# A change to a kernel

A Trainium2 kernel in raw Bass. Each change is traced through the code before it is run; then its result is given, and at the end why.

## The inputs

From the reference program:

~~~python
D_MODEL = 2048
BATCH = 1
SEQ = 256
DEPTH = 1
HEAD_DIM = 128
MOBA_HEADS = D_MODEL // (2 * HEAD_DIM)
MOBA_BLOCK = 256
MOBA_TOPK = 3
MOBA_Q_CHUNK = 64
DIFF_HEADS = D_MODEL // (4 * HEAD_DIM)
DIFF_V_DIM = 2 * HEAD_DIM
DIFF_Q_BLOCK = 128
ROT_DIM = HEAD_DIM // 4
ROPE_THETA = 500000.0
D_FF = 4 * D_MODEL
PLE_DIM = 256
NORM_EPS = 1e-6
MOBA_WIDTH = MOBA_HEADS * HEAD_DIM
DIFF_QK_WIDTH = DIFF_HEADS * 2 * HEAD_DIM
DIFF_V_WIDTH = DIFF_HEADS * DIFF_V_DIM
IN_WIDTH = 3 * MOBA_WIDTH + 2 * DIFF_QK_WIDTH + DIFF_V_WIDTH + 2 * D_MODEL
F32 = jnp.float32
D_MIX = D_MODEL
MLSTM_HEADS = 4
MLSTM_HEAD_DIM = (D_MIX // 2) // MLSTM_HEADS
MLSTM_WIDTH = MLSTM_HEADS * MLSTM_HEAD_DIM
MLSTM_CHUNK = 64
FOX_HEADS = 8
FOX_HEAD_DIM = (D_MIX - MLSTM_WIDTH) // FOX_HEADS
FOX_WIDTH = FOX_HEADS * FOX_HEAD_DIM
FOX_BLOCK = 128
D_FF_2 = ((8 * D_MODEL // 3 + 255) // 256) * 256
CONV_WIDTH = 3
EPS = 1e-6
IN_TOTAL = sum(IN_SIZES)
_drawn_inputs = setup_inputs
def setup_inputs(seed=0):
    out = dict(first_inputs(seed))
    for name, value in second_inputs(seed + 1).items():
        if name != "x":
            out[name + "_2"] = value
    return out
def setup_inputs(seed=0):
    import zlib
    import numpy as np
    out = dict(_drawn_inputs(seed))
    spreads = {}
    factors = {'diff_subln_g': 3.875,
     'g_mix_post': 4.005,
     'g_mlp_pre': 4.309,
     'g_mlp_post': 5.126,
     'g_ple_pre': 8.0,
     'g_ple_post': 5.414,
     'mix_norm_g_2': 6.448,
     'mlstm_out_g_2': 47.173,
     'fox_q_g_2': 8.0,
     'fox_k_g_2': 8.0,
     'ffn_norm_g_2': 6.694,
     'conv_b_2': 8.0,
     'ple_norm_g_2': 64.0,
     'p_2': 2.802,
     'w_ple_gate_2': 4.215,
     'w_ple_proj_2': 2.804}
    for name, (base, spread) in spreads.items():
        noise = np.random.default_rng([zlib.crc32(name.encode()), seed]).standard_normal(out[name].shape)
        drawn = base * np.exp(spread * noise) if base else spread * noise
        out[name] = __import__('jax').numpy.asarray(drawn.astype(out[name].dtype))
    for name, factor in factors.items():
        out[name] = (out[name] * factor).astype(out[name].dtype)
    return out
~~~

## The kernel

This version passes the check below. Parts that the changes do not touch are left out, as marked.

~~~python
from contextlib import ExitStack
import numpy as np
import concourse.bass as bass
from concourse import mybir
F32 = mybir.dt.float32
F32R = mybir.dt.float32r
ALU = mybir.AluOpType
ACT = mybir.ActivationFunctionType
P = 128
TOK = 256
DM = 2048
KT = DM // P
COL = 256
WIDE = 512
RING = 4
# ... lines 16 to 18 left out
FF2 = 5632
# ... lines 20 to 57 left out
G0, U0, WIDE0 = {}, {}, {}
# ... lines 59 to 65 left out
class At:
    def __init__(self, name, i=0, per_g=0, per_u=0, g=0, u=0, w=0, outer_turn=0, outer_units=0, outer_cross=0):
        self.g, self.u = G0[name] + g, U0[name] + u
        self.turn = i * (per_g // RING) + outer_turn
        self.units = i * per_u + outer_units
        self.cross = self.u - WIDE0[name] - w
        self.cross_units = i * per_u + outer_cross
    def halves(self, m):
        return 2 * self.g + m + 2 * RING * self.turn
    def unit(self, u):
        return self.u + u + self.units
    def crossed(self, u):
        return self.cross + u + self.cross_units
def at_triple(name, i, w):
    return At(name, g=8 * i, u=3 * i, w=w)
class Chain:
    def __init__(self, sem):
        self.sem, self.n, self.dyn = sem, 0, 0
# ... lines 84 to 88 left out
def loop(eng, chain, count, steps, body, start=0):
    first, outer = chain.n, chain.dyn
# ... lines 91 to 112 left out
def two_blocks(nc, a, out):
# ... lines 114 to 116 left out
    def sem(name):
        return ctx.enter_context(nc.semaphore(name))
# ... lines 119 to 121 left out
    X1 = sb("X1", [P, KT, 2, TOK], F32R)
    X2 = sb("X2", [P, KT, 2, TOK], F32R)
    G = sb("G", [P, KT, TOK])
    E = sb("E", [P, KT, TOK])
# ... lines 126 to 143 left out
    G_tok, E_tok = (b[:, :, :].rearrange("p k t -> p (k t)").rearrange("p (q d) -> p q d", q=2) for b in (G, E))
    t_tok = t[:, :, :, :].rearrange("p a b c -> p (a b c)").rearrange("p (q c) -> p q c", q=2)
    t_flat, cross_flat = (b[:, :, :, :].rearrange("p a b c -> p (a b c)") for b in (t, cross))
    cross_tok = cross_flat.rearrange("p (q c) -> p q c", q=2)
    G_flat = G[:, :, :].rearrange("p k t -> p (k t)")
    a_moved, g_moved = G_flat[:, 0:1024], G_flat[:, 1024:2048]
    conv, gelu = (G_flat[:, c:c + 1024].rearrange("p (k t) -> p k t", k=4) for c in (2048, 3072))
    def by_blocks(row):
        return row.rearrange("p (t b i) -> p b t i", t=4, b=4)
    def by_features(moved):
        return moved.rearrange("p (g t j) -> p t g j", g=8, t=4)
    def in_groups(tiles):
        return tiles.rearrange("p t (g j) -> p t g j", g=8)
# ... lines 157 to 172 left out
    G_MAX, G_DECAY = G[:, 0:4, :], G[:, 8:16, :]
    def const(name, rows=P):
# ... lines 175 to 189 left out
    def vec(name, k):
        c = col[name]
        return cols[:, bass.ds(c + k, 1)]
    raw_landed = [sem(f"raw_landed{k}") for k in range(RING)]
    const_landed, cols_landed, p_landed = (sem(n) for n in ("const_landed", "cols_landed", "p_landed"))
    first_half_landed, h_landed = [sem(f"first_half_landed{k}") for k in range(2)], sem("h_landed")
    x_landed = [sem(f"x_landed{c}") for c in range(4)]
    squares, x_squared = sem("squares"), sem("x_squared")
    x_sum_ready, col_turned = sem("x_sum_ready"), sem("col_turned")
    gain_row_landed, gain_used = [sem(f"gain_row_landed{k}") for k in range(2)], sem("gain_used")
    diag_ready, row_done, row_ready = sem("diag_ready"), sem("row_done"), sem("row_ready")
    gate_w_landed = sem("gate_w_landed")
    pair_used = sem("pair_used")
    hi_done, lo_done, half_used = sem("hi_done"), sem("lo_done"), sem("half_used")
    cross_done, evac_done = sem("cross_done"), sem("evac_done")
    x_turned, eps_ready, zeros_ready = sem("x_turned"), sem("eps_ready"), sem("zeros_ready")
    p_hi, p_ready = sem("p_hi"), sem("p_ready")
    lam_parts, lam_summed, lam_exps = (sem(n) for n in ("lam_parts", "lam_summed", "lam_exps"))
    sums_done, root_done, norm_done = sem("sums_done"), sem("root_done"), sem("norm_done")
    tile_made, tile_summed, tile_sums, tile_root, tile_norm, tile_h = (
        sem(n) for n in ("tile_made", "tile_summed", "tile_sums", "tile_root", "tile_norm", "tile_h"))
    h_ready = sem("h_ready")
    x1_hi, x1_ready = sem("x1_hi"), sem("x1_ready")
    rope_done = sem("rope_done")
    scores_done, logits_done, exp_done, probs_ready = (sem(n) for n in ("scores_done", "logits_done", "exp_done", "probs_ready"))
    probs_turned, pt_ready, pv_done = sem("probs_turned"), sem("pt_ready"), sem("pv_done")
    o_scaled, o_squares, o_turned, o_root, o_gated, o_hi, o_ready = (sem(n) for n in ("o_scaled", "o_squares", "o_turned", "o_root", "o_gated", "o_hi", "o_ready"))
    sig_done, gated, ple_gated, out_ready = (sem(n) for n in ("sig_done", "gated", "ple_gated", "out_ready"))
    conv_done, hid_done, hid_hi, hid_ready = (sem(n) for n in ("conv_done", "hid_done", "hid_hi", "hid_ready"))
    max_rows_left, decay_rows_left = (sem(n) for n in ("max_rows_left", "decay_rows_left"))
    max_rows_landed, decay_rows_landed = (sem(n) for n in ("max_rows_landed", "decay_rows_landed"))
    gates, gate_split_hi, gate_split_lo = sem("gates"), sem("gate_split_hi"), sem("gate_split_lo")
    wt_arg, wt_done, pt_gated, den_ready = (sem(n) for n in ("wt_arg", "wt_done", "pt_gated", "den_ready"))
    qk_squares, qk_root, qk_normed, qk_turned, q_ready, k_ready = (
        sem(n) for n in ("qk_squares", "qk_root", "qk_normed", "qk_turned", "q_ready", "k_ready"))
    tokens_kept, blocks_made, padded = (sem(n) for n in ("tokens_kept", "blocks_made", "padded"))
    moved_by_sp, moved_by_pool = sem("moved_by_sp"), sem("moved_by_pool")
    out_landed = sem("out_landed")
    ple_left, ple_back = sem("ple_left"), sem("ple_back")
    act_steps, dve_steps, pool_steps = sem("act_steps"), sem("dve_steps"), sem("pool_steps")
    def plan(units):
        rows = []
        for u, (form, op, k0, counts) in enumerate(units):
            for q, n in enumerate(counts):
                rows.append((u, form, op, k0 + sum(counts[:q]), n, q == 0, q == len(counts) - 1))
        return rows
# ... lines 236 to 242 left out
    GATE_BY_ROWS = [(m // 2 % 2, "wide", X1, 4 * (m // 4) + 2 * (m % 2), 2, m in (0, 2), m in (13, 15)) for m in range(16)]
    OUT2 = DOWN = plan([wide2, wide2])
    DOWN3 = [(m // 4 % 2, "wide", X2, 2 * (m % 4), 2, m % 4 == 0, False) for m in range(8)]
    DOWN3 += [(m // 2, "wide", X2, 8 + 2 * (m % 2), 2, False, m % 2 == 1) for m in range(4)]
    DOWN3 += [(u + 2, *rest) for u, *rest in plan(2 * [("wide", X2, 0, 6 * (2,))])]
    DOWN3_ENDS = (9, 11, 17, 23)
# ... lines 249 to 269 stand in the diff
    block = ctx.enter_context(nc.Block())
    @block.sync
    def _(sp):
        def load(at, g, source):
            k = at.g + g
            if not (isinstance(at.turn, int) and k + RING * at.turn < RING):
                sp.wait_ge(lo_done, at.halves(2 * g) - 2 * RING + 2)
            tiles = source.shape[0] // P
            dst = raw[:, k % RING, :, :].rearrange("p k c -> p (k c)")[:, 0:tiles * source.shape[1]]
            sp.dma_start(dst.rearrange("p (k c) -> p k c", k=tiles),
                         source.rearrange("(k p) c -> p k c", p=P)).then_inc(raw_landed[k % RING], 16)
        def wide(at, g, w, col0, row0=0, rows=2048):
            for q in range(rows // 512):
                load(at, g + q, w[bass.ds(row0 + q * 512, 512), bass.ds(col0, WIDE)])
        def unit(at, g, w, col0, row0=0, rows=2048):
# ... lines 285 to 293 left out
        def x_chunk(c):
            sp.dma_start(G[:, 4 * c:4 * c + 4, :], a["x_t"][:, c * 1024:c * 1024 + 1024].rearrange("p (k t) -> p k t", k=4)).then_inc(x_landed[c], 16)
# ... lines 296 to 298 left out
        sp.dma_start(cols[:, :], a["columns"]).then_inc(cols_landed, 16)
# ... lines 300 to 310 left out
        sp.dma_start(con[:, :], a["constants"]).then_inc(const_landed, 16)
        wide(s, 4, w_in, 2048)
        sp.dma_start(h[:, :, :], a["x"][0].rearrange("(a p) d -> p a d", p=P)).then_inc(h_landed, 16)
        for i in range(1, 4):
            heads("moba", i, 0, 1024, 2048, 6144)
        for i in range(4):
            heads("diff", i, 3072, 4096, 5120, 6144 + 1024)
# ... lines 318 to 324 stand in the diff
                s = At(name, i, 8, 2)
                for u in range(2):
                    wide(s, 4 * u, w, i * (2 * WIDE) + u * WIDE)
            loop(sp, Chain(None), 2, 0, body)
        def proj(name, w):
# ... lines 330 to 333 left out
        def wide_and_move(at, w, col0, row0, n, dst):
            wide(at, 0, w, col0, row0, 512)
            if n is not None:
                move_blocks(sp, n, dst, (0, 1), moved_by_sp)
            wide(at, 1, w, col0, row0 + 512, 1536)
# ... lines 339 to 345 stand in the diff
                    wide_and_move(s, a["w_down"][0], (u - 4) * WIDE, b * 2048, n, t_flat)
        loop(sp, Chain(None), 4, 0, ffn1)
        w = a["w_ple_gate"][0]
        for c in range(4):
            for u in range(2):
                load(At("gate1"), 2 * c + u, w[c * 512:c * 512 + 512, u * WIDE:u * WIDE + WIDE])
# ... lines 352 to 357 left out
                unit(s, 2 * u, w_in2, c + i * COL)
        loop(sp, Chain(None), 4, 0, mlstm)
        def fox(i):
            s = At("fox", i, 12, 6)
            for q in range(2):
# ... lines 363 to 377 stand in the diff
                for n in range(4):
                    wide_and_move(At(name, g=8 * pairs + 4 * n, u=2 * pairs + n, **outer), w, n * WIDE, col0, last + n if n < 2 else None, dst(n))
            else:
                s = At(name, g=8 * pairs, u=2 * pairs)
                wide(s, 0, w, 0, col0, 512)
                move_blocks(sp, last, dst(0), (0, 1), moved_by_sp)
                wide(s, 1, w, 0, col0 + 512, 512)
                wide(s, 2, w, WIDE, col0, 1024)
# ... lines 386 to 397 stand in the diff
        for n in range(7):
            leave(n + 1, n % 2, n // 2 * 512, n // 2 * 512 + 512)
        leave(8, 1, 1536, 1792)
        leave(9, 1, 1792, 2048)
        sp.wait_ge(out_landed, 16 * 9)
    @block.gpsimd
    def _(pool):
        steps = Chain(pool_steps)
        def gain_row(j, gain):
            pool.dma_start(gain_rows[:, j % 2, :], a[gain][0][(j % 4) * WIDE:(j % 4) * WIDE + WIDE].partition_broadcast(P)).then_inc(gain_row_landed[j % 2], 16)
        pool.wait_ge(rope_done, 1)
        for j in range(2):
# ... lines 410 to 415 stand in the diff
            pool.dma_start(gate_w[:, :, c0:c0 + n], w_in2[:, src:src + n].rearrange("(k p) c -> p k c", p=P)).then_inc(gate_w_landed, 16)
        gb = a["mlstm_gate_bias_2"][0]
        for r0, n, src in ((0, 4, gb[4:8]), (4, 8, a["fox_f_bias_2"][0]), (12, 4, gb[0:4])):
            pool.dma_start(small[r0:r0 + n, 40:41], src.rearrange("(k c) -> k c", c=1)).then_inc(gate_w_landed, 16)
# ... lines 420 to 427 stand in the diff
            pool.wait_ge(gain_used, j - 5)
            gain_row(j, "g_mlp_post" if j < 8 else "g_ple_post")
        for u in range(4):
            pool.wait_ge(evac_done, U0["proj2"] + u + 1)
            pool.dma_start(ple_kept[:, u * WIDE:u * WIDE + WIDE].rearrange("(q p) c -> p q c", p=P), E_tok[:, :, u * WIDE:u * WIDE + WIDE]).then_inc(ple_left, 16)
        pool.wait_ge(gates, 12)
        pool.dma_start(gate_rows[8:16, :], GR[4:12, 4]).then_inc(decay_rows_left, 16)
        pool.wait_ge(gates, 21)
        pool.dma_start(gate_rows[0:4, :], pads[0][:, P:384]).then_inc(max_rows_left, 16)
        pool.wait_ge(max_rows_left, 16)
        pool.dma_start(G_MAX, gate_rows[0:4, :].partition_broadcast(P)).then_inc(max_rows_landed, 16)
# ... lines 439 to 449 stand in the diff
        A = nc.scalar.activation
        def hi(at, m):
            k = 2 * at.g + m + LEAD
            if isinstance(at.turn, int) and k + 8 * at.turn in (0, 2):
                act.wait_ge(first_half_landed[k // 2], 16)
            else:
                act.wait_ge(raw_landed[(k // 2) % RING], 16 * (k // 2 // RING + 1) + 16 * at.turn)
            if not (isinstance(at.turn, int) and k + 8 * at.turn < RING):
                act.wait_ge(half_used, k - RING + 1 + 8 * at.turn)
            A(split[:, k % RING, :, 0, :], raw[:, (k // 2) % RING, HALF * (k % 2):HALF * (k % 2) + HALF, :], ACT.Copy).then_inc(hi_done, 1)
        def evac(at, m, u):
            s = (at.u + u) % 2
            act.wait_ge(half_used, at.halves(m) + 1)
            A(cross[:, s], ps[:, 2 * s:2 * s + 2, TOK:512], ACT.Copy).then_inc(cross_done, 1)
        def each_half(at, rows, after, final=False, split_made=None, begun=0):
            for m, (u, form, _, _, _, _, last) in enumerate(rows):
                if m >= begun and not (final and m + LEAD >= len(rows)):
                    hi(at, m)
                if split_made:
                    split_made(m)
                if last and form != "wide":
                    evac(at, m, u)
                after(m)
        def gained_hi_tile(q):
            for pair in range(2):
                act.wait_ge(x_turned, TURNED3 + 2 * q + pair + 1)
                for kt in (2 * pair, 2 * pair + 1):
                    ins = A(X1[:, kt, 0, q * P:q * P + P], pw[:, 2 * q + pair, kt % 2 * P:kt % 2 * P + P], ACT.Copy, scale=vec("g_ple_pre", kt))
                ins.then_inc(x1_hi, 1)
        def root(k):
            act.wait_ge(sums_done, k + 1)
            A(norm_root[:, k, :], norm_ms[:, k, :], ACT.Sqrt, bias=eps_col, scale=1.0 / DM).then_inc(root_done, 1)
        def row(r, bank, dst):
            act.wait_ge(row_done, r)
            A(dst, pw[:, bank, 0:TOK], ACT.Copy).then_inc(row_ready, 1)
        def square(k, c, tokens, tiles=(0, 1)):
            for q in tiles:
                if squared(k) or c or q:
                    act.wait_ge(squares, squared(k) + 2 * c + q)
                A(junk[:, :], tokens(q), ACT.Square, accum_out=norm_sq[:, k, q, c:c + 1]).then_inc(squares, 1)
        def square_h(k, c):
            square(k, c, lambda q: h[:, q, columns(c)])
        def gained_hi(e, c, gain):
            for pair in range(2):
                act.wait_ge(x_turned, turned(e) + 2 * c + pair + 1)
                for k in range(2):
# ... lines 496 to 501 stand in the diff
        for c in range(4):
            act.wait_ge(x_landed[c], 16)
            for kt in range(4 * c, 4 * c + 4):
                ins = A(X1[:, kt, 0, :], G[:, kt, :], ACT.Copy, scale=vec("g_mix_pre", kt))
                if kt % 2:
                    ins.then_inc(x1_hi, 1)
            if c < LEAD:
                hi(At("moba"), c - LEAD)
        def set_up_steps(m):
# ... lines 511 to 513 left out
            if m == 5:
                act.wait_ge(sums_done, 1)
                A(rn[:, 0, :], pw[:, 0, 0:TOK], ACT.Sqrt, bias=eps_col, scale=1.0 / DM).then_inc(root_done, 1)
# ... lines 517 to 526 left out
        def copy_pt(k, heads, turned_probs=PT):
            for hh in range(heads):
                act.wait_ge(probs_turned, k + hh + 1)
                A(turned_probs[:, hh, :], pw[:, hh, 0:384], ACT.Copy).then_inc(pt_ready, 1)
# ... lines 531 to 534 left out
        def o_square(values, scale=(1.0, 1.0)):
# ... lines 536 to 600 left out
        def branch(n):
            s = at_triple("branch", n, 3 * n)
            def after(m):
# ... lines 604 to 608 left out
                    o_norm(3)
                if n == 0 and m == 8:
                    diff_hi(3)
                if m == 7:
                    if n:
# ... lines 614 to 624 stand in the diff
                kt = 4 * c + 2 * pair
                A(X1[:, kt:kt + 2, 0, :], pw[:, 2 * (c % 2) + pair, :].rearrange("p (k t) -> p k t", k=2), ACT.Copy).then_inc(x1_hi, 1)
        for n in range(4):
            branch(n)
        def plain(name, rows, g=0, u=0, per=(4, 2), **outer):
# ... lines 630 to 632 left out
        def embed(k, operand):
            act.wait_ge(p_landed, 16 * (k + 1))
            A(operand[:, :, 0, :], emb[k], ACT.Copy).then_inc(p_hi, 1)
        def out1(i):
            s = At("out1", i, 8, 2)
            def after(m):
# ... lines 639 to 641 left out
                if m % 8 == 7:
                    u = m // 8
                    act.wait_ge(half_used, s.halves(m) + 1)
# ... lines 645 to 649 left out
        def proj_unit(at, u, g0, banks=None):
            if u % 2 == 0:
                act.wait_ge(pair_used, g0 + u // 2 + 1)
            else:
                act.wait_ge(half_used, at.halves(u) + 1)
            act.wait_ge(evac_done, at.unit(u))
            s = (at.u + u) % 2
            A(E_tok[:, :, columns(u)], ps[:, 2 * s:2 * s + 2, :] if banks is None else banks, ACT.Copy).then_inc(evac_done, 1)
# ... lines 658 to 669 left out
        def keep_tokens(s, m, u, k, func):
            act.wait_ge(half_used, s.halves(m) + 1)
# ... lines 672 to 678 left out
        def hidden_hi(k, tiles):
            for pair in range(2):
                p0 = 2 * pair
                A(in_groups(X2[:, 4 * k + p0:4 * k + p0 + 2, 0, :]), tiles[:, p0:p0 + 2], ACT.Copy).then_inc(hid_hi, 1)
        def ffn1(b):
# ... lines 684 to 690 stand in the diff
                def after(m):
                    if first and i == 0:
                        if m == 0:
                            square_h(2, 0)
                            gained_hi(2, 3, "g_mlp_pre")
# ... lines 696 to 927 left out
        fox(0)
        fox(1)
        def out2(i):
            s = At("out2", i, 8, 2)
# ... lines 932 to 941 stand in the diff
        act.wait_ge(evac_done, U0["out2"] + 4)
        square_h(7, 3)
        def ffn2(name, b, pairs, c0):
            outer = dict(outer_turn=b * 12, outer_units=b * 12)
            def finish(i):
                act.wait_ge(hid_done, c0 + i + 1)
                hidden_hi(i, in_groups(conv))
            def up(i):
                s = At(name, i, 8, 2, **outer)
                c = c0 + i
                def after(m):
                    if c == 0:
                        if m == 0:
                            gained_hi(5, 3, "ffn_norm_g_2")
# ... lines 956 to 961 stand in the diff
                        keep_tokens(s, m, m // 8, 7, ACT.Copy)
                    if m == 12:
                        wait_for_move(act, FFN2_MOVES + 2 * c)
                        A(in_groups(a_pad[:, :, 2:TOK + 2]), by_features(a_moved), ACT.Copy).then_inc(padded, 1)
                    if m == 14:
                        act.wait_ge(conv_done, c + 1)
                        for j in range(4):
                            ins = A(gelu[:, j, :], conv[:, j, :], ACT.Gelu, bias=vec("conv_b_2", 4 * c + j))
                        ins.then_inc(sig_done, 1)
                each_half(s, UP, after)
            def down(i):
                each_half(At(name, i, 8, 2, g=8 * pairs, u=2 * pairs, **outer), DOWN, lambda m: finish(pairs - 1) if i == 0 and m == 4 else None)
            def last_down(s):
# ... lines 975 to 984 stand in the diff
            if name == "ffn2":
                down(0)
                down(1)
            else:
                last_down(At(name, g=8 * pairs, u=2 * pairs))
# ... lines 990 to 992 left out
        def last_gate(s):
# ... lines 994 to 997 left out
            A(t_tok[:, 0, :], ps[:, bank, :], ACT.Sigmoid, scale=norm_col[:, 8, 0:1]).then_inc(sig_done, 1)
            act.wait_ge(half_used, s.halves(15) + 1)
            A(t_tok[:, 1, 0:TOK], ps[:, bank + 1, 0:TOK], ACT.Sigmoid, scale=norm_col[:, 8, 1:2]).then_inc(sig_done, 1)
            A(t_tok[:, 1, TOK:512], ps[:, bank + 1, TOK:512], ACT.Sigmoid, scale=norm_col[:, 8, 1:2]).then_inc(sig_done, 1)
        def gate2(i):
            s = At("gate2", i, 8, 2)
            def after(m):
                if i == 0 and m == 1:
                    act.wait_ge(evac_done, U0["ffn2b"] + 10)
# ... lines 1007 to 1023 left out
    def _(dve):
        steps = Chain(dve_steps)
        TT, STT = nc.vector.tensor_tensor, nc.vector.scalar_tensor_tensor
        def settled():
            dve.wait_ge(dve_steps, steps.done())
        def lo(at, m):
            k = 2 * at.g + m + LEAD
            dve.wait_ge(hi_done, k + 1 + 8 * at.turn)
            TT(split[:, k % RING, :, 1, :], raw[:, (k // 2) % RING, HALF * (k % 2):HALF * (k % 2) + HALF, :],
               split[:, k % RING, :, 0, :], ALU.subtract).then_inc(lo_done, 1)
        def evac(at, u, dst):
            s = (at.u + u) % 2
            dve.wait_ge(cross_done, at.crossed(u) + 1)
            TT(dst, ps[:, 2 * s:2 * s + 2, 0:TOK], cross[:, s], ALU.add).then_inc(evac_done, 1)
        def evac_normed(at, u, dst, norm):
# ... lines 1039 to 1042 left out
            TT(dst, dst, over(norm, 2), ALU.mult).then_inc(evac_done, 1)
        def evac_tokens(at, u, k, dst):
# ... lines 1045 to 1049 left out
            nc.vector.tensor_scalar(dst[:, 1, :], dst[:, 1, :], norm_col[:, k, 1:2], None, ALU.mult).then_inc(evac_done, 1)
        def evac_values(at, u, k):
            evac_tokens(at, u, k, V)
        def gained_lo(e, c, gain):
            for pair in range(2):
                dve.wait_ge(x1_hi, made(e) + 2 * c + pair + 1)
                for k in range(2):
# ... lines 1057 to 1062 stand in the diff
            for kt in (2 * pair, 2 * pair + 1):
                ins = STT(X1[:, kt, 1, ts], pw[:, 2 * q + pair, kt % 2 * P:kt % 2 * P + P], vec("g_ple_pre", kt), X1[:, kt, 0, ts], ALU.mult, ALU.subtract)
            ins.then_inc(x1_ready, 1)
        def wide_sums(at, m, u):
            dve.wait_ge(half_used, at.halves(m) + 1)
            s = (at.u + u) % 2
            return ps[:, 2 * s:2 * s + 2, :]
        def evaced(at, u):
            dve.wait_ge(evac_done, at.unit(u) + 1)
        def each_half(at, rows, after, final=False, begun=0):
            for m in range(len(rows)):
                if m >= begun and not (final and m + LEAD >= len(rows)):
                    lo(at, m)
                after(m)
# ... lines 1077 to 1091 left out
        def add_normed_tile(c, q, done):
            STT(h[:, q, columns(c)], G_tok[:, q, columns(c)], norm_col[:, 3, q:q + 1], h[:, q, columns(c)], ALU.mult, ALU.add).then_inc(done, 1)
# ... lines 1094 to 1156 left out
        def logits(scores, k, tables, scale, probs=PR):
# ... lines 1158 to 1177 left out
        def o_scale(n, values, dst, more=None):
# ... lines 1179 to 1259 left out
        def branch(n):
            s = at_triple("branch", n, 3 * n)
            cs = columns(n)
            def after(m):
# ... lines 1264 to 1270 left out
                    diff_lo(3)
                if m == 11:
                    dve.wait_ge(evac_done, s.unit(1))
                    TT(G_tok[:, :, cs], G_tok[:, :, cs], wide_sums(s, 11, 1), ALU.mult).then_inc(evac_done, 1)
                if m == 15:
# ... lines 1276 to 1287 stand in the diff
                kt = 4 * c + 2 * pair
                TT(X1[:, kt:kt + 2, 1, :], pw[:, 2 * (c % 2) + pair, :].rearrange("p (k t) -> p k t", k=2), X1[:, kt:kt + 2, 0, :],
                   ALU.subtract).then_inc(x1_ready, 1)
        for n in range(4):
            branch(n)
        def embed(k, operand):
            dve.wait_ge(p_hi, k + 1)
            TT(operand[:, :, 1, :], emb[k], operand[:, :, 0, :], ALU.subtract).then_inc(p_ready, 1)
        def out1(i):
            s = At("out1", i, 8, 2)
            def after(m):
# ... lines 1299 to 1301 left out
                if m % 8 == 7:
# ... lines 1303 to 1308 left out
                    TT(G_tok[:, :, columns(n)], wide_sums(s, m, m // 8), row, ALU.mult).then_inc(evac_done, 1)
# ... lines 1310 to 1313 left out
        dve.wait_ge(evac_done, U0["out1"] + 4)
# ... lines 1315 to 1332 left out
        def hidden_lo(k, n, tiles):
            for pair in range(2):
                dve.wait_ge(hid_hi, n + pair + 1)
                p0 = 2 * pair
                hi_part, lo_part = (in_groups(X2[:, 4 * k + p0:4 * k + p0 + 2, part, :]) for part in range(2))
                TT(lo_part, tiles[:, p0:p0 + 2], hi_part, ALU.subtract).then_inc(hid_ready, 1)
        def ffn1(b):
            first = isinstance(b, int) and b == 0
            last = isinstance(b, int) and b == 3
            outer = dict(outer_turn=b * 8, outer_units=b * 8)
# ... lines 1343 to 1361 left out
            def down(i):
                s = At("ffn1", i, 8, 2, g=16, u=4, **outer)
                def after(m):
# ... lines 1365 to 1369 left out
                    if m % 8 == 7:
                        u = m // 8
                        dst = G_tok[:, :, columns(2 * i + u)]
# ... lines 1373 to 1474 left out
        def gate_steps(m):
# ... lines 1476 to 1495 left out
            if m == 8:
# ... lines 1497 to 1501 left out
                for k in range(8):
                    src, dst, back = pads[k % 2], pads[1 - k % 2], 1 << k
# ... lines 1504 to 1564 left out
        def fox(i):
# ... lines 1566 to 1579 left out
            def decay(q):
                for hh in range(2):
                    rows = G_DECAY[:, 2 * q + hh, :]
# ... lines 1583 to 1622 left out
        def add_h(at, m, u, n):
            cs = columns(n)
            dve.wait_ge(evac_done, at.unit(u))
            TT(h[:, :, cs], h[:, :, cs], wide_sums(at, m, u), ALU.add).then_inc(evac_done, 1)
        def out2(i):
            s = At("out2", i, 8, 2)
# ... lines 1629 to 1638 stand in the diff
        steps.step(nc.vector.memset(a_pad[:, :, 0:2], 0.0))
        def ffn2(name, b, pairs, c0):
            outer = dict(outer_turn=b * 12, outer_units=b * 12)
            def gate_hidden(i):
                c = c0 + i
                wait_for_move(dve, FFN2_MOVES + 2 * c + 1)
                dve.wait_ge(sig_done, 4 + c + 1)
                TT(in_groups(conv), by_features(g_moved), in_groups(gelu), ALU.mult).then_inc(hid_done, 1)
# ... lines 1647 to 1685 left out
            def down(i):
                s = At(name, i, 8, 2, g=8 * pairs, u=2 * pairs, **outer)
                def after(m):
                    if i == 0:
                        finish_last(m)
                    if m % 8 == 7:
                        add_h(s, m, m // 8, 2 * i + m // 8)
                each_half(s, DOWN, after)
# ... lines 1694 to 1704 stand in the diff
            if name == "ffn2":
                down(0)
                down(1)
            else:
                last_down(At(name, g=8 * pairs, u=2 * pairs))
# ... lines 1710 to 1712 left out
        def gated_tile(sig, q, c0, c1):
# ... lines 1714 to 1717 left out
            TT(h[:, q, cs], h[:, q, cs], t_tok[:, q, c0:c1], ALU.add).then_inc(out_ready, 1)
        def gate2(i):
# ... lines 1720 to 1747 left out
    def _(pe):
# ... lines 1749 to 1769 left out
        def wide_tile(banks, x, w, start, stop, tokens):
            for q in tokens:
                dst = banks[:, q, :].rearrange("p (a c) -> p a c", a=2)
# ... lines 1773 to 1777 left out
        def each_half(at, rows, ready=None, before=None, start=0, amid=None):
            for m, (u, form, op, k0, per, first, last) in list(enumerate(rows))[start:]:
                if before:
                    before(m)
                if first:
                    unit_start(at, u)
                if ready:
                    ready(m, u, k0 + per)
                pe.wait_ge(lo_done, at.halves(m) + 1)
                if amid and m >= 14:
                    blocks(at, m, u, form, op, 0, range(k0, k0 + 2), first, False)
                    amid(m)
                    blocks(at, m, u, form, op, 2, range(k0 + 2, k0 + per), False, last).then_inc(half_used, 1)
                else:
                    blocks(at, m, u, form, op, 0, range(k0, k0 + per), first, last).then_inc(half_used, 1)
        def by_tiles(at, rows, m0, before, amid=None):
# ... lines 1794 to 1819 left out
        def turn(e, c, rows=h):
            if c >= 2:
                pe.wait_ge(x1_ready, made(e) + 2 * c - 2)
            for pair in range(2):
                for k in range(2):
                    kt = 4 * c + 2 * pair + k
                    for q in range(2):
                        ins = T(pw[:, 2 * (c % 2) + pair, k * TOK + q * P:k * TOK + q * P + P], rows[:, q, kt * P:kt * P + P], ident)
                ins.then_inc(x_turned, 1)
# ... lines 1829 to 1922 left out
        def weigh_diff(j):
            pe.wait_ge(evac_done, U0["diff"] + 3 * (j - j % 2) + 3)
# ... lines 1925 to 1929 left out
        def branch(n):
            def before(m):
                if n == 0 and m == 3:
                    turn_o(2, 0, O1)
                    weigh_diff(3)
                if n == 0 and m == 8:
                    pe.wait_ge(o_ready, 11)
# ... lines 1937 to 1949 stand in the diff
        def last_mix(m):
            if m == 3:
                pe.wait_ge(gated, 4)
                turn(1, 3, G_tok)
# ... lines 1954 to 1958 left out
        def proj_unit(at, u, op, tile, banks=None):
# ... lines 1960 to 1962 left out
            if u % 2 == 0:
                pe.wait_ge(lo_done, at.halves(2 * g) + 2)
            first = blocks(at, 2 * g, u, "wide", op, u % 2, (tile,), True, False, banks=banks)
            last = blocks(at, 2 * g + 1, u, "wide", op, u % 2, (tile + 1,), False, True, banks=banks)
            if u % 2 == 0:
                last.then_inc(pair_used, 1)
            else:
                first.then_inc(half_used, 1)
                last.then_inc(half_used, 1)
# ... lines 1972 to 1978 left out
        pe.wait_ge(evac_done, U0["proj1"] + 2)
        turn_normed(2, 0, 1)
        def ffn1(b):
            outer = dict(outer_turn=b * 8, outer_units=b * 8)
# ... lines 1983 to 1985 left out
            def hidden(m, u, upto):
# ... lines 1987 to 2012 left out
        def last_turns(m):
            if m in (5, 8):
                turn_normed(3, 1, 2 + m // 8)
        at = At("gate1")
        by_tiles(at, GATE_BY_ROWS, 0, gate1_before, gate1_amid)
        each_half(at, GATE_BY_ROWS, x1_is(3), last_turns, start=4)
# ... lines 2019 to 2115 left out
        fox(1)
        def out2(i):
            s = At("out2", i, 8, 2)
            def before(m):
                if i == 0:
# ... lines 2121 to 2130 stand in the diff
        def ffn2(name, b, pairs, c0):
            outer = dict(outer_turn=b * 12, outer_units=b * 12)
            def start_up(m):
                if m == 1:
                    pe.wait_ge(evac_done, U0["out2"] + 4)
                    turn(5, 3)
            def hidden(m, u, upto):
                if u == 0:
                    pe.wait_ge(hid_ready, 32 + 2 * c0 + upto // 2)
            for i in range(pairs):
                each_half(At(name, i, 8, 2, **outer), UP, x1_is(5), start_up if c0 + i == 0 else None)
            if name == "ffn2":
# ... lines 2143 to 2154 stand in the diff
        def gate2_turn(m):
            if m == 2:
                pe.wait_ge(evac_done, U0["ffn2b"] + 10)
                turn(6, 3)
        each_half(At("gate2"), GATE, x1_is(6), gate2_turn)
# ... lines 2160 to 2179 left out
~~~

## The check

Each version is built for the chip and then run in the instruction-level simulator with its race detector on. The run must end, and the outputs must be finite and agree with the reference within bounds. A version can fail by a data race, a semaphore race, a deadlock, NaN or inf, wrong values, a read of memory that it has not written, or a refusal by the build. The simulator fills memory that was never written with NaN and refuses most reads of bytes that still belong to an earlier tile. The race detector takes semaphore waits and drains, with what follows from them, as order. Queue order serves between TensorE's matmuls and transposes, except in the row-tile case below; on another engine it does not order a compute instruction's write after an earlier compute instruction's read, whatever the distance. It also counts as data races, when nothing orders them, two engines on one PSUM bank and 32-partition quadrant, reads included; two matmuls from different row tiles of one tiling mode into one bank and quadrant; and two Pool instructions in which different Q7 cores both read or both write the same 16 partitions, the cores being counted from each operand's start partition. A wait on an engine's compute instruction covers its earlier compute instructions. Most reads of SBUF or PSUM bytes last written under another tensor's name are refused, padding included.

## Change 1, to the kernel above

~~~diff
--- before.py
+++ after.py
@@ -249,21 +249,23 @@
     FOX = plan(2 * [tokens1, tokens1, tokens1])
     def columns(n):
         return slice(n * WIDE, n * WIDE + WIDE) if isinstance(n, int) else bass.ds(n * WIDE, WIDE)
-    SHIFT = {e: 2 * (e > 2) for e in range(7)}
+    TURNED = {1: -6, 2: 2, 3: 12, 4: 20, 5: 22, 6: 24}
     def turned(e):
-        return 8 * (e - 1) + SHIFT[e]
+        return TURNED[e]
     def made(e):
-        return 8 * e + SHIFT[e]
-    TURNED3, MADE3 = 16, 24
+        return 8 * e + 2 * (e > 2)
+    TURNED3, MADE3 = 10, 24
     def squared(k):
         return 8 * (k - 1)
-    FFN2_MOVES = 16
-    def move_blocks(queue, n, dst, quadrants, moved):
+    MIX_MOVES, FFN1_MOVES, OUT2_MOVES, FFN2_MOVES, DOWN3_MOVES = 0, 3, 19, 22, 44
+    MIX_MOVED = [E[:, 4 * c:4 * c + 4, :].rearrange("p k t -> p (k t)") for c in range(3)]
+    DOWN3_ROUTES = [(cross_flat, t_flat), (a_moved, g_moved), (cross_flat, t_flat)]
+    def move_blocks(queue, n, dst, quadrants, moved, src=cross_flat):
         queue.wait_ge(blocks_made, n + 1)
         for a in quadrants:
             for b in range(4):
-                src = cross_flat[32 * a:32 * a + 32].rearrange("p (q b c) -> p q b c", q=2, b=4)[:, :, b, :]
-                queue.dma_start(dst[32 * b:32 * b + 32].rearrange("p (q a c) -> p q a c", q=2, a=4)[:, :, a, :], src).then_inc(moved, 16)
+                rows = src[32 * a:32 * a + 32].rearrange("p (q b c) -> p q b c", q=2, b=4)[:, :, b, :]
+                queue.dma_start(dst[32 * b:32 * b + 32].rearrange("p (q a c) -> p q a c", q=2, a=4)[:, :, a, :], rows).then_inc(moved, 16)
     def wait_for_move(eng, n):
         eng.wait_ge(moved_by_sp, 128 * (n + 1))
         eng.wait_ge(moved_by_pool, 128 * (n + 1))
@@ -318,7 +320,10 @@
         for n in range(4):
             s = at_triple("branch", n, 3 * n)
             wide(s, 0, w_in, 8192 + n * WIDE)
-            wide(s, 4, a["w_br_moba"][0], n * WIDE, rows=1024)
+            wide(s, 4, a["w_br_moba"][0], n * WIDE, rows=512)
+            if n:
+                move_blocks(sp, MIX_MOVES + n - 1, MIX_MOVED[n - 1], (0, 1), moved_by_sp)
+            wide(s, 5, a["w_br_moba"][0], n * WIDE, 512, 512)
             wide(s, 6, a["w_br_diff"][0], n * WIDE, rows=1024)
         def square(name, w):
             def body(i):
@@ -339,7 +344,7 @@
         def ffn1(b):
             for u in range(8):
                 s = At("ffn1", g=4 * u, u=u, outer_turn=b * 8, outer_units=b * 8)
-                n = b * 4 + (u - 2) if 2 <= u < 6 else None
+                n = FFN1_MOVES + b * 4 + (u - 2) if 2 <= u < 6 else None
                 if u < 4:
                     wide_and_move(s, a["w_up"][0], b * 2048 + u * WIDE, 0, n, t_flat)
                 else:
@@ -363,15 +368,16 @@
                 for u, c in enumerate((4104, 5128, 6152)):
                     unit(s, 6 * q + 2 * u, w_in2, c + q * COL + i * (2 * COL))
         loop(sp, Chain(None), 2, 0, fox)
-        square("out2", a["w_out_2"][0])
+        for u in range(4):
+            wide_and_move(At("out2", g=4 * u, u=u), a["w_out_2"][0], u * WIDE, 0, OUT2_MOVES + u - 2 if u > 1 else None, t_flat)
         def ffn2(name, b, pairs, c0):
             outer = dict(outer_turn=b * 12, outer_units=b * 12)
             col0 = c0 * WIDE
             def dst(u):
                 return g_moved if u % 2 else a_moved
             for u in range(2 * pairs):
-                n = FFN2_MOVES + 2 * c0 + u - 2 if u > 1 else None
-                wide_and_move(At(name, g=4 * u, u=u, **outer), a["w_up_2"][0], u % 2 * FF2 + col0 + u // 2 * WIDE, 0, n, dst(u))
+                n = FFN2_MOVES + 2 * c0 + u - 2 if u > 1 else OUT2_MOVES + 2 if c0 + u == 0 else None
+                wide_and_move(At(name, g=4 * u, u=u, **outer), a["w_up_2"][0], u % 2 * FF2 + col0 + u // 2 * WIDE, 0, n, t_flat if c0 + u == 0 else dst(u))
             last = FFN2_MOVES + 2 * c0 + 2 * pairs - 2
             w = a["w_down_2"][0]
             if name == "ffn2":
@@ -386,12 +392,21 @@
                 wide(s, 4, w, 0, col0 + 1024, 512)
                 move_blocks(sp, last + 1, dst(1), (0, 1), moved_by_sp)
                 wide(s, 5, w, WIDE, col0 + 1024, 512)
-                for n in range(2, 4):
-                    wide(s, 3 * n, w, n * WIDE, col0, 1536)
+                wide(s, 6, w, 2 * WIDE, col0, 1536)
+                wide(s, 9, w, 3 * WIDE, col0, 512)
+                for n in range(2):
+                    src, moved_to = DOWN3_ROUTES[n]
+                    move_blocks(sp, DOWN3_MOVES + n, moved_to, (0, 1), moved_by_sp, src)
+                    wide(s, 10 + n, w, 3 * WIDE, col0 + 512 + 512 * n, 512)
         ffn2("ffn2", 0, 4, 0)
         ffn2("ffn2", 1, 4, 4)
         ffn2("ffn2b", 0, 3, 8)
-        square("gate2", a["w_ple_gate_2"][0])
+        w = a["w_ple_gate_2"][0]
+        wide(At("gate2"), 0, w, 0, 0, 1024)
+        move_blocks(sp, DOWN3_MOVES + 2, t_flat, (0, 1), moved_by_sp)
+        wide(At("gate2"), 2, w, 0, 1024, 1024)
+        for u in range(1, 4):
+            wide(At("gate2", g=4 * u, u=u), 0, w, u * WIDE)
         def leave(ready, q, c0, c1):
             sp.wait_ge(out_ready, ready)
             sp.dma_start(out[0, q * P:q * P + P, c0:c1], h[:, q, c0:c1]).then_inc(out_landed, 16)
@@ -410,6 +425,8 @@
             gain_row(j, "g_mix_post")
         pool.wait_ge(o_ready, 12)
         pool.dma_start(emb[0], a["p_t"][:, :].rearrange("p (k t) -> p k t", k=2)).then_inc(p_landed, 16)
+        for n in range(3):
+            move_blocks(pool, MIX_MOVES + n, MIX_MOVED[n], (2, 3), moved_by_pool)
         pool.wait_ge(gated, 4)
         w_in2 = a["w_in_2"][0]
         for c0, n, src in ((0, 4, 4100), (4, 8, 7176), (12, 4, 4096)):
@@ -420,8 +437,8 @@
         for j in range(2, 6):
             pool.wait_ge(evac_done, U0["out1"] + j - 1)
             gain_row(j, "g_mix_post" if j < 4 else "g_mlp_post")
-        for n in range(FFN2_MOVES):
-            move_blocks(pool, n, t_flat, (2, 3), moved_by_pool)
+        for n in range(16):
+            move_blocks(pool, FFN1_MOVES + n, t_flat, (2, 3), moved_by_pool)
         pool.wait_ge(hid_ready, 32)
         pool.dma_start(emb[1], a["p_2_t"][:, :].rearrange("p (k t) -> p k t", k=2)).then_inc(p_landed, 16)
         for j in range(6, 12):
@@ -439,11 +456,16 @@
         pool.wait_ge(decay_rows_left, 16)
         pool.dma_start(G_DECAY, gate_rows[8:16, :].partition_broadcast(P)).then_inc(decay_rows_landed, 16)
         pool.wait_ge(ple_left, 16 * 4)
+        for n in range(3):
+            move_blocks(pool, OUT2_MOVES + n, t_flat, (2, 3), moved_by_pool)
         for n in range(FFT2 // 2):
             move_blocks(pool, FFN2_MOVES + n, g_moved if n % 2 else a_moved, (2, 3), moved_by_pool)
         pool.wait_ge(hid_ready, 32 + FFT2 // 2)
         for q in range(2):
             pool.dma_start(E_tok[:, q, :], ple_kept[q * P:q * P + P, :]).then_inc(ple_back, 16)
+        for n in range(3):
+            src, moved_to = DOWN3_ROUTES[n]
+            move_blocks(pool, DOWN3_MOVES + n, moved_to, (2, 3), moved_by_pool, src)
     @block.scalar
     def _(act):
         steps = Chain(act_steps)
@@ -496,6 +518,13 @@
                     kt = 4 * c + 2 * pair + k
                     ins = A(X1[:, kt, 0, :], pw[:, 2 * (c % 2) + pair, k * TOK:k * TOK + TOK], ACT.Copy, scale=vec(gain, kt))
                 ins.then_inc(x1_hi, 1)
+        def gained_hi_moved(n, c, gain, moved_to):
+            wait_for_move(act, n)
+            for k in range(4):
+                kt = 4 * c + k
+                ins = A(X1[:, kt, 0, :].rearrange("p (g j) -> p g j", g=8), by_features(moved_to)[:, k], ACT.Copy, scale=vec(gain, kt))
+                if k % 2:
+                    ins.then_inc(x1_hi, 1)
         act.wait_ge(eps_ready, 1)
         A(small[:, 62:63], eps_col, ACT.Sqrt)
         act.wait_ge(cols_landed, 16)
@@ -614,11 +643,17 @@
                         act.wait_ge(gated, n)
                     token_unit(s, 7, 0, ACT.Sigmoid, lambda q: t_tok[:, q, :])
                 if n == 3 and m == 9:
-                    mix_hi(0)
-                    mix_hi(1)
-                if n == 3 and m == 13:
-                    mix_hi(2)
+                    act.wait_ge(half_used, s.halves(7) + 1)
+                    mix_hi_moved(0)
+                    mix_hi_moved(1)
+                if n == 3 and m == 12:
+                    mix_hi_moved(2)
             each_half(s, BRANCH, after)
+        def mix_hi_moved(c):
+            wait_for_move(act, MIX_MOVES + c)
+            for pair in range(2):
+                kt = 4 * c + 2 * pair
+                A(in_groups(X1[:, kt:kt + 2, 0, :]), by_features(MIX_MOVED[c])[:, 2 * pair:2 * pair + 2], ACT.Copy).then_inc(x1_hi, 1)
         def mix_hi(c):
             for pair in range(2):
                 act.wait_ge(x_turned, turned(1) + 2 * c + pair + 1)
@@ -684,7 +719,7 @@
             first = isinstance(b, int) and b == 0
             outer = dict(outer_turn=b * 8, outer_units=b * 8)
             def finish(k):
-                wait_for_move(act, b * 4 + k)
+                wait_for_move(act, FFN1_MOVES + b * 4 + k)
                 hidden_hi(k, by_features(t_flat))
             def up(i):
                 s = At("ffn1", i, 8, 2, **outer)
@@ -932,10 +967,11 @@
             def after(m):
                 if i == 0:
                     finish_fox(1, m)
-                if m % 8 == 3 and (i or m > 7):
+                if m % 8 == 4 and (i or m > 7):
                     n = 2 * i + m // 8 - 1
+                    act.wait_ge(evac_done, U0["out2"] + n + 1)
                     square_h(7, n)
-                    gained_hi(5, n, "ffn_norm_g_2")
+                    gained_hi_moved(OUT2_MOVES + n, n, "ffn_norm_g_2", t_flat)
             each_half(s, OUT2, after)
         out2(0)
         out2(1)
@@ -956,6 +992,7 @@
                             root(7)
                         if m == 7:
                             act.wait_ge(norm_done, 8)
+                            act.wait_ge(x1_ready, made(5) + 6)
                     if m == 4 and i:
                         finish(i - 1)
                     if m % 8 == 7:
@@ -975,10 +1012,11 @@
                 def after(m):
                     if m == 4:
                         finish(pairs - 1)
-                    if m in (13, 15, 21):
-                        n = (13, 15, 21).index(m)
+                    if m in (14, 16, 22):
+                        n = (14, 16, 22).index(m)
+                        act.wait_ge(evac_done, U0["ffn2b"] + 6 + n + 1)
                         square_h(8, n)
-                        gained_hi(6, n, "ple_norm_g_2")
+                        gained_hi_moved(DOWN3_MOVES + n, n, "ple_norm_g_2", DOWN3_ROUTES[n][1])
                 each_half(s, DOWN3, after)
             for i in range(pairs):
                 up(i)
@@ -1057,6 +1095,18 @@
                     kt = 4 * c + 2 * pair + k
                     ins = STT(X1[:, kt, 1, :], pw[:, 2 * (c % 2) + pair, k * TOK:k * TOK + TOK], vec(gain, kt), X1[:, kt, 0, :], ALU.mult, ALU.subtract)
                 ins.then_inc(x1_ready, 1)
+        def gained_lo_moved(e, c, gain, moved_to):
+            for pair in range(2):
+                dve.wait_ge(x1_hi, made(e) + 2 * c + pair + 1)
+                for k in (2 * pair, 2 * pair + 1):
+                    kt = 4 * c + k
+                    hi_part, lo_part = (X1[:, kt, part, :].rearrange("p (g j) -> p g j", g=8) for part in range(2))
+                    ins = STT(lo_part, by_features(moved_to)[:, k], vec(gain, kt), hi_part, ALU.mult, ALU.subtract)
+                ins.then_inc(x1_ready, 1)
+        def turn_rows(rows, c, src=cross_flat):
+            for q in range(2):
+                ins = nc.vector.transpose(src[:, q * WIDE:q * WIDE + WIDE], by_blocks(rows[:, q, columns(c)]))
+            ins.then_inc(blocks_made, 1)
         def gained_lo_pair(q, pair):
             dve.wait_ge(x1_hi, MADE3 + 2 * q + pair + 1)
             ts = slice(q * P, q * P + P)
@@ -1276,12 +1326,23 @@
                     TT(t_tok, t_tok, wide_sums(s, 15, 2), ALU.mult).then_inc(evac_done, 1)
                     evaced(s, 2)
                     TT(G_tok[:, :, cs], G_tok[:, :, cs], t_tok, ALU.add).then_inc(gated, 1)
+                    if n < 3:
+                        dve.wait_ge(gated, n + 1)
+                        if n:
+                            wait_for_move(dve, MIX_MOVES + n - 1)
+                        turn_rows(G_tok, n)
                 if n == 3 and m == 9:
-                    mix_lo(0)
-                    mix_lo(1)
-                if n == 3 and m == 13:
-                    mix_lo(2)
+                    mix_lo_moved(0)
+                    mix_lo_moved(1)
+                if n == 3 and m == 12:
+                    mix_lo_moved(2)
             each_half(s, BRANCH, after)
+        def mix_lo_moved(c):
+            for pair in range(2):
+                dve.wait_ge(x1_hi, made(1) + 2 * c + pair + 1)
+                kt = 4 * c + 2 * pair
+                hi_part, lo_part = (in_groups(X1[:, kt:kt + 2, part, :]) for part in range(2))
+                TT(lo_part, by_features(MIX_MOVED[c])[:, 2 * pair:2 * pair + 2], hi_part, ALU.subtract).then_inc(x1_ready, 1)
         def mix_lo(c):
             for pair in range(2):
                 dve.wait_ge(x1_hi, made(1) + 2 * c + pair + 1)
@@ -1629,10 +1690,14 @@
             def after(m):
                 if i == 0 and m == 2:
                     finish_fox(1)
-                if m % 8 == 4 and (i or m > 7):
-                    gained_lo(5, 2 * i + m // 8 - 1, "ffn_norm_g_2")
+                if m % 8 == 5 and (i or m > 7):
+                    gained_lo_moved(5, 2 * i + m // 8 - 1, "ffn_norm_g_2", t_flat)
                 if m % 8 == 7:
-                    add_h(s, m, m // 8, 2 * i + m // 8)
+                    n = 2 * i + m // 8
+                    add_h(s, m, m // 8, n)
+                    if n < 3:
+                        evaced(s, m // 8)
+                        turn_rows(h, n)
             each_half(s, OUT2, after)
         out2(0)
         out2(1)
@@ -1694,11 +1759,15 @@
             def last_down(s):
                 def after(m):
                     finish_last(m)
-                    if m in (14, 16, 22):
-                        gained_lo(6, (14, 16, 22).index(m), "ple_norm_g_2")
+                    if m in (15, 17, 23):
+                        n = (15, 17, 23).index(m)
+                        gained_lo_moved(6, n, "ple_norm_g_2", DOWN3_ROUTES[n][1])
                     if m in DOWN3_ENDS:
                         n = DOWN3_ENDS.index(m)
                         add_h(s, m, n, n)
+                        if n < 3:
+                            evaced(s, n)
+                            turn_rows(h, n, DOWN3_ROUTES[n][0])
                 each_half(s, DOWN3, after)
             for i in range(pairs):
                 up(i)
@@ -1937,13 +2006,6 @@
                     turn_o(3, 0, O1)
                 if n == 0 and m == 12:
                     pe.wait_ge(o_ready, 12)
-                if n == 3 and m == 9:
-                    pe.wait_ge(gated, 2)
-                    turn(1, 0, G_tok)
-                    turn(1, 1, G_tok)
-                if n == 3 and m == 13:
-                    pe.wait_ge(gated, 3)
-                    turn(1, 2, G_tok)
             each_half(at_triple("branch", n, 3 * n), BRANCH, None, before)
         for n in range(4):
             branch(n)
@@ -2121,10 +2183,6 @@
                     finish_fox(s, 1, m)
                     if m == 7:
                         pe.wait_ge(o_ready, 24)
-                if m % 8 == 2 and (i or m > 7):
-                    u = 2 * i + m // 8 - 1
-                    pe.wait_ge(evac_done, U0["out2"] + u + 1)
-                    turn(5, u)
             each_half(s, OUT2, None, before)
         out2(0)
         out2(1)
@@ -2143,12 +2201,7 @@
                 for i in range(2):
                     each_half(At(name, i, 8, 2, g=8 * pairs, u=2 * pairs, **outer), DOWN, hidden)
             else:
-                each_half(At(name, g=8 * pairs, u=2 * pairs), DOWN3, hidden, last_turns)
-        def last_turns(m):
-            if m in (12, 14, 20):
-                u = (12, 14, 20).index(m)
-                pe.wait_ge(evac_done, U0["ffn2b"] + 6 + u + 1)
-                turn(6, u)
+                each_half(At(name, g=8 * pairs, u=2 * pairs), DOWN3, hidden)
         ffn2("ffn2", 0, 4, 0)
         ffn2("ffn2", 1, 4, 4)
         ffn2("ffn2b", 0, 3, 8)
~~~

### Trace

1. The hunks, in order.
- Constants: `TURNED` replaces `SHIFT`; `TURNED3` 16→10; move numbers MIX 0, FFN1 3, OUT2 19, FFN2 22, DOWN3 44; `MIX_MOVED` views of `E`; `move_blocks` takes `src`.
- SP: mix moves inside `branch`; ffn1 renumbered; out2, ffn2, last down and gate2 interleave moves.
- Pool: 3 mix, 16 ffn1, 3 out2, 22 ffn2, 3 down3 moves.
- ACT: `gained_hi_moved`, `mix_hi_moved`; new waits on `half_used`, `evac_done`, `x1_ready`.
- DVE: `gained_lo_moved`, `turn_rows` (transposes into `cross_flat` or `a_moved`, incrementing `blocks_made`), `mix_lo_moved`.
- PE: nine `turn` calls and their waits removed.

2. Does the `x_turned` count agree? Old `turned`: e=1..6 gives 0, 8, 18, 26, 34, 42. Only c=3 remains for e=1, giving 2 increments; the wait is -6+6+pair+1 = 1, 2. e=2 starts at 2 and ends at 10 = `TURNED3`. 18-6 = 12, 26-6 = 20, ending at 28. e=5, c=3: 22+6+1 = 29, 30. e=6: 24+6+1 = 31, 32. All agree. `made` is unchanged and each moved function gives two increments per c. In the remaining `turn(e,3)`, `x1_ready >= made(e)+4` is still met by the moved lo steps.

3. Move counts. `FFN2_MOVES + 2*c`, c up to 10, ends at 43; DOWN3 takes 44..46. Each move gives 8 DMAs × 16 = 128 per queue. SP order: 0,1,2 in branch n=1..3; 3..18; 19, 20 at out2 u=2,3; 21 at ffn2 `c0+u == 0`; 22..43; 44, 45; 46 in gate2. Pool has the same order. The producers of `blocks_made` for ffn1 and ffn2 are left out.

4. Layout. `by_blocks` gives src[32a+i, q, b, t, j] = row[q, 32a+j, 128t+32b+i], a 32×32 block transpose as the Trainium skill "VectorE: DVE Perf Modes" describes. The move puts it at dst[32b'+i, q, a', ...], and the index roles must match those `by_features` reads: (g=(q,a'), t, j). With src partition 32a+i holding feature-low i of tokens 32a+j, block b goes to partitions 32b+i, slot (q,a,t,j): feature 128t+32b+i, token 128q+32a+j. This matches `X1[:, 4c+t]`. All operands are SBUF, which is legal.

5. Mix moves: is `cross` free? `turn_rows(G_tok, n)` waits `gated >= n+1` and move n-1 complete. Branch units use `token_unit`/`wide_sums`; the last diff use of `cross` was read by DVE `evac_normed`, whose `evac_done` DVE waits on at m=11 and in `evaced(s, 2)`. Move 2 is awaited by ACT at n=3, m=12, ahead of any later ACT write to `cross`.

6. `E[:, 0:12]` as destination. Moves are issued after `gated >= 1`, which follows all of branch 0's PE work. What `E` holds then is left out. `emb[0]` is loaded after `o_ready >= 12`; its storage is left out.

7. Deadlock in branch? SP move n-1 sits after group 4 of branch n, which needs lo of half 1 of branch n, issued ahead by `LEAD`; `blocks_made` comes at m=15 of branch n-1. Group 5 follows the move. No cycle forms. Writes to X1 at n=3, m=9 follow `half_used >= s.halves(7)+1`, the last PE read of X1 by the gate unit. The removed `gated` waits are replaced through `blocks_made`.

8. Can a cumulative wait be met by the next move's increments? Move 19 is awaited by ACT at out2 m=12; `blocks_made` 21 comes at DVE m=15, after `gained_lo_moved` at m=13, which waits on ACT's `x1_hi`. ACT's wait precedes move 20. The same holds for 20 and 21. Mix: move 1 needs DVE's `wait_for_move(dve, 0)`, move 2 its wait on 1, so each earlier value is reached before further increments start.

9. Out2 buffers. `turn_rows(h, 1)` overwrites `cross`; move 19 is complete through ACT's wait and `x1_hi`. Move 20 overwrites `t_flat`, last read by DVE's STT at m=13; `blocks_made` comes from a later DVE instruction, and a wait on it covers earlier ones. ACT's reads are covered by `x1_hi`. Move 21's `t_flat` is read by DVE at out2(1) m=13; ACT's `keep_tokens` at ffn2 m=7 now waits `x1_ready >= made(5)+6`, which closes it. On SP, move 21 is issued after out2's last loads and ffn2 group 0, while ACT waits for it at out2(1) m=12. Group 0 of ffn2 needs lo of out2(1) half 9, which precedes; no cycle. `square_h(7, n)` gains its `evac_done` wait.

10. Last down, move 44. `turn_rows(h, 0, cross_flat)` at DVE m=9. Move 43's source is `cross_flat`; DVE's `gate_hidden` waits `FFN2_MOVES+2c+1` = 43 for c=10 inside `finish_last`, whose lines are left out; PE half 8 needs that hidden data (`upto` 10) and `add_h` at m=9 follows PE half 9, which orders it.

11. Move 45: `turn_rows(h, 1, a_moved)` at DVE m=11, with `evaced(s, 1)` only. `a_moved` was read by ACT at up m=12, `g_moved` by DVE `gate_hidden`, both earlier and ordered. Are moves 44 and 45 kept apart? `blocks_made` 45 comes at m=9, 46 at m=11. Between them DVE has no `wait_for_move`, and ACT waits for move 44 only at m=14. The separate routes exist because both may be in flight.

12. SP queue: `wide(s, 9)`, move 44, `wide(s, 10)`, move 45. Load of group 10 waits `lo_done >= halves(20)-6` = halves(14), that is lo of half 13, issued by DVE at m = 13-LEAD, at most 13. ACT at m=14 first issues hi(14+LEAD), then waits `moved_by_sp >= 128*45`. Nothing orders SP's issue of move 45 after that wait or after completion of move 44. On Pool it is plainer: move 44's eight DMAs, `wait_ge(blocks_made, 46)`, then eight more on `moved_by_pool`, with no wait on `moved_by_pool`.

13. Consequence. ACT's wait `moved_by_pool >= 5760` can be met by a mix of increments from moves 44 and 45. The Trainium skill "DMA: Bandwidth & Descriptors" states that two DMAs in flight on one semaphore let such a wait pass before the first has landed, and that completion is not FIFO per issuing engine. In time, Pool's move 44 also waits behind `ple_back` loads, but has about two halves to land; SP's move 44 is issued after group 9's load, which needs lo of half 11 (DVE m = 11-LEAD), and move 45 at about m=11 or later. Whichever lands first, the increments past 5760 are unordered with the wait for 5760, on every schedule. If the wait value were not credited, the following read of `t_flat` by `gained_hi_moved` would show as a data race instead.

14. Move 46: DVE m=17 runs `gained_lo_moved` n=1 first, whose `x1_hi` follows ACT's wait on move 45; `cross` and `t_flat` are free. SP issues it after gate2 group 1, which needs lo of down half 19; ACT waits at m=22, and its hi there needs gate2 group 0 at most for LEAD ≤ 2, group 1 at LEAD 3; both precede the move.

15. Weighing. Counts, layout and waits close through out2. The one fault the printed lines show is the wait for move 44 at 5760, unordered with move 45's increments on both `moved_by_sp` and `moved_by_pool`. The contents of `E` in step 6 stay unseen. The forecast is a semaphore race in the last down projection.

Verdict before the run: it fails with a semaphore race (chance of passing: 35 in 100).

### Result

The version failed with a semaphore race.

~~~text
SemaphoreRace: Activation (I-5860) waits for semaphore $194 moved_by_sp >= 5760, which can be met by SP (I-1406) (incremented it to 5648), SP (I-1407) (incremented it to 5664), SP (I-1408) (incremented it to 5680), SP (I-1409) (incremented it to 5696), SP (I-1410) (incremented it to 5712), SP (I-1411) (incremented it to 5728), SP (I-1412) (incremented it to 5744), SP (I-1413) (incremented it to 5760) and also by SP (I-1417) (incremented it to 5776), SP (I-1418) (incremented it to 5792), SP (I-1419) (incremented it to 5808), SP (I-1420) (incremented it to 5824), SP (I-1421) (incremented it to 5840), SP (I-1422) (incremented it to 5856), SP (I-1423) (incremented it to 5872), SP (I-1424) (incremented it to 5888): on hardware the wait may pass after either.
~~~

## Trying a fix

Steps 11 to 13 found it: 5760 is 128 × 45, the Activation wait for move 44. SP I-1406 to I-1413 are that move; I-1417 to I-1424 are move 45. `moved_by_pool` has the same slip. Each queue must wait for move 44's increments before issuing move 45; DVE need not stall.

~~~diff
--- before.py
+++ after.py
@@ -397,4 +397,6 @@
                 for n in range(2):
                     src, moved_to = DOWN3_ROUTES[n]
+                    if n:
+                        sp.wait_ge(moved_by_sp, 128 * (DOWN3_MOVES + n))
                     move_blocks(sp, DOWN3_MOVES + n, moved_to, (0, 1), moved_by_sp, src)
                     wide(s, 10 + n, w, 3 * WIDE, col0 + 512 + 512 * n, 512)
@@ -466,4 +468,6 @@
         for n in range(3):
             src, moved_to = DOWN3_ROUTES[n]
+            if n:
+                pool.wait_ge(moved_by_pool, 128 * (DOWN3_MOVES + n))
             move_blocks(pool, DOWN3_MOVES + n, moved_to, (2, 3), moved_by_pool, src)
     @block.scalar
~~~

Each queue's later increments now follow the increments that reach 5760, so Activation's wait is sound although it may come later. The DMAs of move 44 are already issued and need nothing behind them, so the new waits close no cycle. Counts and buffers stay as they were. The remaining risk is a second fault behind this one, such as a left-out reader of `E`, `t` or `G`; the printed orders around those buffers hold. Chance of passing: 84 in 100.

The patched version passed the check.

The run confirms that waiting on each queue's own count cures the reported race; the patched version was not run on a chip. It gives up the overlap of moves 44 and 45 that the separate routes allowed, and holds back SP's load of group 11 too. SP's loop has no `n == 2`; Pool's wait there repeats existing order, since `blocks_made` for move 46 already follows Activation's wait on move 45. No run tested the Pool hunk alone. `wait_for_move(dve, DOWN3_MOVES)` before `turn_rows(h, 1, a_moved)` was another place to mend.

## Why change 1 failed

The Trainium skill "DMA: Bandwidth & Descriptors" gives the rule: a later DMA's completions can fill the count on a shared semaphore. An uncounted increment is safe when ordered after the wait or after the increments it counted; the patch supplies the second. Before the change PE transposes, counted by `x_turned`, fed these lines without DMA.

On a chip ScalarE could then read `t_flat` before it has fully landed (not run).

The trace in hindsight. Steps 11 to 13 decided it, and they hold.

Step 14 has a false number: "group 1 at LEAD 3". At `m == 22`, `hi` takes half 22 + 3 = 25, which is gate2's half 1 and lies in group 0; group 1 begins at LEAD 4. The conclusion there is unaffected.

Steps 3, 5, 6 and 10 rested partly on left-out lines: the ffn producers of `blocks_made`, the last use of `cross`, the contents of `E`, and `finish_last`. The patched version keeps those uses and passed, so the check accepts them. The Pool twin from step 12 was not in the message; the patched version orders it too.

To carry over. When a change gives two consecutive DMA moves separate buffers so that both can be in flight, check whether they still increment one cumulative semaphore, and whether anything waits for the earlier move's count. If so, the later move's increments must be ordered after that wait or after the increments it counts, or the later move needs its own semaphore.
